# A change to a kernel

A Trainium2 kernel in Tile for eight cores. Each change is traced through the code before it is run; then its result is given, and at the end why.

## The reference

~~~python
import jax, jax.numpy as jnp
from jax import lax
import numpy as np
D_MODEL = 2048
BATCH = 1
SEQ = 256
DEPTH = 1
HEAD_DIM = 128
N_HEADS_MOBA = D_MODEL // (2 * HEAD_DIM)
N_HEADS_FOX = D_MODEL // (2 * HEAD_DIM)
MOBA_WIDTH = N_HEADS_MOBA * HEAD_DIM
FOX_WIDTH = N_HEADS_FOX * HEAD_DIM
MOBA_BLOCK = 256
MOBA_TOPK = 3
MOBA_Q_CHUNK = 64
FOX_Q_BLOCK = 128
D_FF = 4 * D_MODEL
RMS_EPS = 1e-6
IN_WIDTHS = (MOBA_WIDTH, MOBA_WIDTH, MOBA_WIDTH,
             FOX_WIDTH, FOX_WIDTH, FOX_WIDTH,
             N_HEADS_FOX,
             D_MODEL, D_MODEL)
D_IN = sum(IN_WIDTHS)
kernel_name = "moba_fox_gated_hybrid_layer"
def rms_norm(x, g):
    xf = x.astype(jnp.float32)
    y = xf * lax.rsqrt(jnp.mean(xf * xf, axis=-1, keepdims=True) + RMS_EPS)
    return (y * g.astype(jnp.float32)).astype(x.dtype)
def split_heads(t, n_heads):
    b, s, _ = t.shape
    return t.reshape(b, s, n_heads, HEAD_DIM).transpose(0, 2, 1, 3)
def merge_heads(t):
    b, h, s, d = t.shape
    return t.transpose(0, 2, 1, 3).reshape(b, s, h * d)
def to_chunks(a, c):
    a = a.reshape(a.shape[:2] + (a.shape[2] // c, c) + a.shape[3:])
    return jnp.moveaxis(a, 2, 0)
def from_chunks(a):
    a = jnp.moveaxis(a, 0, 2)
    return a.reshape(a.shape[:2] + (a.shape[2] * a.shape[3],) + a.shape[4:])
def alibi_slopes(n_heads):
    return jnp.exp2(-8.0 * jnp.arange(1, n_heads + 1, dtype=jnp.float32) / n_heads)
def moba_attention(q, k, v):
    b, h, s, d = q.shape
    s_pad = -(-s // MOBA_BLOCK) * MOBA_BLOCK
    pad = ((0, 0), (0, 0), (0, s_pad - s), (0, 0))
    q, k, v = jnp.pad(q, pad), jnp.pad(k, pad), jnp.pad(v, pad)
    nb = s_pad // MOBA_BLOCK
    n_sel = min(MOBA_TOPK, nb)
    scale = HEAD_DIM ** -0.5
    slopes = alibi_slopes(h)[None, :, None]
    kb = k.reshape(b, h, nb, MOBA_BLOCK, d)
    vb = v.reshape(b, h, nb, MOBA_BLOCK, d)
    kmean = jnp.mean(kb.astype(jnp.float32), axis=3)
    gate = jnp.einsum('bhtd,bhnd->bhtn', q.astype(jnp.float32), kmean)
    q_blk = jnp.arange(s_pad) // MOBA_BLOCK
    past = jnp.arange(nb)[None, :] < q_blk[:, None]
    gate = jnp.where(past, gate, -jnp.inf)
    top_vals, sel = lax.top_k(gate, n_sel)
    valid = jnp.isfinite(top_vals)
    bi = jnp.arange(b)[:, None, None, None]
    hi = jnp.arange(h)[None, :, None, None]
    blk_off = jnp.arange(MOBA_BLOCK)
    def chunk(args):
        ci, qc, selc, validc = args
        q_pos = ci * MOBA_Q_CHUNK + jnp.arange(MOBA_Q_CHUNK)
        own = (ci * MOBA_Q_CHUNK) // MOBA_BLOCK
        k_own = lax.dynamic_index_in_dim(kb, own, axis=2, keepdims=False)
        v_own = lax.dynamic_index_in_dim(vb, own, axis=2, keepdims=False)
        dist_own = (q_pos[:, None] - (own * MOBA_BLOCK + blk_off)[None, :])
        s_own = jnp.einsum('bhcd,bhsd->bhcs', qc, k_own).astype(jnp.float32) * scale
        s_own = s_own - slopes[..., None] * jnp.abs(dist_own).astype(jnp.float32)
        s_own = jnp.where(dist_own >= 0, s_own, -jnp.inf)
        k_sel = kb[bi, hi, selc]
        v_sel = vb[bi, hi, selc]
        s_sel = jnp.einsum('bhcd,bhcjsd->bhcjs', qc, k_sel).astype(jnp.float32) * scale
        sel_pos = selc[..., None] * MOBA_BLOCK + blk_off
        dist_sel = jnp.abs(q_pos[None, None, :, None, None] - sel_pos).astype(jnp.float32)
        s_sel = s_sel - slopes[..., None, None] * dist_sel
        s_sel = jnp.where(validc[..., None], s_sel, -jnp.inf)
        c, j = selc.shape[2], selc.shape[3]
        scores = jnp.concatenate([s_sel.reshape(b, h, c, j * MOBA_BLOCK), s_own], axis=-1)
        p = jax.nn.softmax(scores, axis=-1).astype(v.dtype)
        p_sel = p[..., :j * MOBA_BLOCK].reshape(b, h, c, j, MOBA_BLOCK)
        p_own = p[..., j * MOBA_BLOCK:]
        return (jnp.einsum('bhcjs,bhcjsd->bhcd', p_sel, v_sel)
                + jnp.einsum('bhcs,bhsd->bhcd', p_own, v_own))
    nc = s_pad // MOBA_Q_CHUNK
    out = lax.map(chunk, (jnp.arange(nc), to_chunks(q, MOBA_Q_CHUNK),
                          to_chunks(sel, MOBA_Q_CHUNK), to_chunks(valid, MOBA_Q_CHUNK)))
    return from_chunks(out)[:, :, :s]
def forgetting_attention(q, k, v, f_logit, b_forget):
    b, h, s, d = q.shape
    scale = HEAD_DIM ** -0.5
    log_f = jax.nn.log_sigmoid(f_logit.astype(jnp.float32) + b_forget.astype(jnp.float32))
    c = jnp.cumsum(log_f, axis=1).transpose(0, 2, 1)
    key_pos = jnp.arange(s)
    def chunk(args):
        ci, qc, cq = args
        sc = jnp.einsum('bhcd,bhsd->bhcs', qc, k).astype(jnp.float32) * scale
        sc = sc + cq[..., None] - c[:, :, None, :]
        q_pos = ci * FOX_Q_BLOCK + jnp.arange(FOX_Q_BLOCK)
        sc = jnp.where(q_pos[:, None] >= key_pos[None, :], sc, -jnp.inf)
        p = jax.nn.softmax(sc, axis=-1).astype(v.dtype)
        return jnp.einsum('bhcs,bhsd->bhcd', p, v)
    nc = s // FOX_Q_BLOCK
    cq = c.reshape(b, h, nc, FOX_Q_BLOCK).transpose(2, 0, 1, 3)
    out = lax.map(chunk, (jnp.arange(nc), to_chunks(q, FOX_Q_BLOCK), cq))
    return from_chunks(out)
def setup_float32(seed: int = 0) -> dict:
    key = jax.random.key(0)
    ks = jax.random.split(key, 11)
    f32 = jnp.float32
    def normal(k, shape, scale):
        return jax.random.normal(k, shape, f32) * scale
    return {
        "x": normal(ks[0], (BATCH, SEQ, D_MODEL), 1.0),
        "norm_mix_g": 1.0 + normal(ks[1], (D_MODEL,), 0.02),
        "w_in": normal(ks[2], (D_MODEL, D_IN), D_MODEL ** -0.5),
        "b_forget": 2.0 + normal(ks[3], (N_HEADS_FOX,), 0.5),
        "w_proj_a": normal(ks[4], (MOBA_WIDTH, D_MODEL), MOBA_WIDTH ** -0.5),
        "w_proj_b": normal(ks[5], (FOX_WIDTH, D_MODEL), FOX_WIDTH ** -0.5),
        "w_out": normal(ks[6], (D_MODEL, D_MODEL), D_MODEL ** -0.5),
        "norm_mlp_g": 1.0 + normal(ks[7], (D_MODEL,), 0.02),
        "w_up": normal(ks[8], (D_MODEL, D_FF), D_MODEL ** -0.5),
        "w_down": normal(ks[9], (D_FF, D_MODEL), D_FF ** -0.5),
        "norm_final_g": 1.0 + normal(ks[10], (D_MODEL,), 0.02),
    }
def reference_float32(x, norm_mix_g, w_in, b_forget, w_proj_a, w_proj_b, w_out,
              norm_mlp_g, w_up, w_down, norm_final_g):
    split_idx = list(np.cumsum(IN_WIDTHS)[:-1])
    for _ in range(DEPTH):
        hn = rms_norm(x, norm_mix_g)
        z = hn @ w_in
        q_a, k_a, v_a, q_b, k_b, v_b, f_logit, g_a, g_b = jnp.split(z, split_idx, axis=-1)
        a = moba_attention(split_heads(q_a, N_HEADS_MOBA), split_heads(k_a, N_HEADS_MOBA),
                           split_heads(v_a, N_HEADS_MOBA))
        bfx = forgetting_attention(split_heads(q_b, N_HEADS_FOX), split_heads(k_b, N_HEADS_FOX),
                                   split_heads(v_b, N_HEADS_FOX), f_logit, b_forget)
        a = merge_heads(a) @ w_proj_a
        bfx = merge_heads(bfx) @ w_proj_b
        merged = jax.nn.sigmoid(g_a) * a + jax.nn.sigmoid(g_b) * bfx
        x = x + merged @ w_out
        hm = rms_norm(x, norm_mlp_g)
        x = x + jnp.square(jax.nn.relu(hm @ w_up)) @ w_down
    return rms_norm(x, norm_final_g)
_drawn_inputs = setup_float32
def setup_float32(seed=0):
    import zlib
    import numpy as np
    out = dict(_drawn_inputs(seed))
    spreads = {}
    factors = {'norm_mix_g': 5.752, 'norm_mlp_g': 3.209, 'norm_final_g': 2.87}
    for name, (base, spread) in spreads.items():
        noise = np.random.default_rng([zlib.crc32(name.encode()), seed]).standard_normal(out[name].shape)
        drawn = base * np.exp(spread * noise) if base else spread * noise
        out[name] = __import__('jax').numpy.asarray(drawn.astype(out[name].dtype))
    for name, factor in factors.items():
        out[name] = (out[name] * factor).astype(out[name].dtype)
    return out
def setup_inputs():
    return {k: jnp.asarray(v).astype(jnp.bfloat16) for k, v in setup_float32(0).items()}
def reference(**inputs):
    out = reference_float32(**{k: v.astype(jnp.float32) for k, v in inputs.items()})
    return jax.tree.map(lambda v: v.astype(jnp.bfloat16), out)
~~~

## The kernel

This version passes the check below. Parts that the changes do not touch are left out, as marked.

~~~python
import contextlib
import numpy as np
import ml_dtypes
from concourse import mybir, bass
BF = mybir.dt.bfloat16
F32 = mybir.dt.float32
F32R = mybir.dt.float32r
ALU = mybir.AluOpType
ACT = mybir.ActivationFunctionType
AX = mybir.AxisListType
D = 2048
KT = 16
EPS = 1e-6
SCALE = 128.0 ** -0.5
NEG = -1e30
ALL = ("core_a", "core_b", "hbm")
def input_shard_spec():
    return {
        "w_proj_a": (None, ALL),
        "w_proj_b": (None, ALL),
        "w_out": (None, ALL),
        "norm_mlp_g": (ALL,),
        "w_up": (None, ALL),
        "w_down": (ALL, None),
    }
def _consts():
    bf = ml_dtypes.bfloat16
    pick = np.eye(8).astype(bf)
    par = np.zeros((8, 4), np.float32)
    for c in range(8):
        if c < 4:
            par[c, 0] = 2.0 ** -(2 * c + 1)
            par[c, 1] = 2.0 ** -(2 * c + 2)
        else:
            par[c, 2] = -1.0
            par[c, 3] = -1.0
    return pick, par.astype(bf)
def kernel(tc, ins, outs):
    nc = tc.nc
    x = ins["x"]
    w_in = ins["w_in"]
    out = outs[0]
    pick_np, par_np = _consts()
    pick_d = nc.inline_tensor(pick_np, name="c_pick")
    par_d = nc.inline_tensor(par_np, name="c_par")
    V, S, T = nc.vector, nc.scalar, nc.tensor
    with (
        tc.sbuf_pool(name="w", bufs=1) as wp,
        tc.sbuf_pool(name="act", bufs=1) as ap,
        tc.sbuf_pool(name="tmp", bufs=2) as tp,
        tc.psum_pool(name="ps", bufs=8) as pp,
        tc.manual_schedule(engines={mybir.EngineType.PE, mybir.EngineType.DVE, mybir.EngineType.Activation, mybir.EngineType.SP}),
    ):
        def bank(name):
            return pp.tile([128, 512], F32, name=name, tag="ps")
        queued = []
        held = {}
        def wait_for(inst, name, why):
            tc.add_manual_dep(inst, name, mybir.DependencyInfo(mybir.DependencyClass.Sync, mybir.DependencyReason.DATA), reason=why)
        def mark(name, i):
            for inst in held.get(name, ()):
                wait_for(inst, i.ins.name, "exchange first")
        def load(dst, src, after=None, small=False):
            i = nc.sync.dma_start(out=dst, in_=src, allow_slow_non_contiguous=True)
            if small:
                return
            depth = 7 if len(queued) < 18 else 4
            if len(queued) >= depth:
                wait_for(i.ins, queued[-depth].name, "bounded load queue")
            if after:
                held.setdefault(after, []).append(i.ins)
            queued.append(i.ins)
        early = ap.tile([128, 384], BF, name="early")
        ones = ap.tile([128, 128], BF, name="ones")
        identr = ap.tile([128, 128], F32R, name="identr")
        pick = ap.tile([128, 8], BF, name="pick")
        par = ap.tile([128, 6], F32, name="par")
        prow = ap.tile([128, 6], BF, name="prow")
        gst = ap.tile([128, 128], BF, name="gst")
        g_my = ap.tile([128, 128], BF, name="g_my")
        g_mlp = ap.tile([128, 128], BF, name="g_mlp")
        g3 = ap.tile([128, 256], BF, name="g3")
        g3d = ap.tile([128, 8, 16], BF, name="g3d")
        x_sb = ap.tile([128, 2, D // 2], BF, name="x_sb")
        x_my = ap.tile([128, 256], BF, name="x_my")
        x_own = ap.tile([128, 2, 256], BF, name="x_own")
        xT = ap.tile([128, 8, 256], BF, name="xT")
        xm_src = ap.tile([128, 274], BF, name="xm_src")
        xm_all = ap.tile([128, 8, 274], BF, name="xm_all")
        wq = wp.tile([128, KT, 770], BF, name="wq", tag="wA")
        wg = wp.tile([128, KT, 2, 256], BF, name="wg", tag="wB")
        wpa = wp.tile([128, 8, 256], BF, name="wpa")
        wpb = wp.tile([128, 8, 256], BF, name="wpb")
        wo = wp.tile([128, KT, 256], BF, name="wo")
        wu = wp.tile([128, KT, 1024], BF, name="wu")
        ident = early[:, 0:128]
        tri = early[:, 128:256]
        mask = early[:, 256:384]
        P = nc.gpsimd
# ... lines 100 to 109 left out
        warm = ap.tile([128, 256], BF, name="warm")
        V.memset(warm[:], 1.0)
        epsb = ap.tile([128, 1], F32, name="epsb")
        V.memset(epsb[:], EPS)
        pid_dve = nc.vector.partition_id()
        w3 = w_in[:, :].rearrange("(k p) n -> p k n", p=128)
        xv = x[0, :, :].rearrange("(h p) d -> p h d", p=128)
        def load_x(c, halves=(0, 1)):
            hs = slice(halves[0], halves[-1] + 1)
            load(x_sb[:, hs, c * 512:(c + 1) * 512], xv[:, hs, c * 512:(c + 1) * 512], small=len(halves) == 1)
        def load_w(c, js, after=None):
            ks = slice(4 * c, 4 * c + 4)
            for j in js:
                load(wq[:, ks, j * 256:(j + 1) * 256], w3[:, ks, bass.ds(qoff + j * 1024, 256)], after)
# ... lines 124 to 131 left out
        pid_sp = nc.sync.partition_id()
# ... lines 133 to 165 left out
        wdA = wp.tile([128, 6, D], BF, name="wdA", tag="wA")
        wdB = wp.tile([128, 2, D], BF, name="wdB", tag="wB")
        wd = [wdA[:, f, :] for f in range(6)] + [wdB[:, f, :] for f in range(2)]
        for n in range(4):
            ns = slice(n * 512, n * 512 + 512)
            for c in range(0, 6, 2):
                load(wdA[:, c:c + 2, ns], wd3[:, c:c + 2, ns])
            load(wdB[:, :, ns], wd3[:, 6:8, ns])
        load(pick[:], pick_d[bass.ds(pid_sp, 1), :].broadcast_to([128, 8]), small=True)
        load(g3[:], ins["norm_final_g"][bass.ds(pid_sp * 256, 256)].unsqueeze(0).broadcast_to([128, 256]), small=True)
        load(g3d[:], ins["norm_final_g"][:].rearrange("(j c) -> j c", c=256)[:, 240:256].unsqueeze(0).broadcast_to([128, 8, 16]), small=True)
        groups = [list(range(8))]
        o_src = [ap.tile([128, 256], BF, name=f"o_src{h}") for h in range(2)]
        o_all = [ap.tile([128, 8, 256], BF, name=f"o_all{h}", tag=f"fo{h}") for h in range(2)]
        m_src = [ap.tile([128, 256], BF, name=f"m_src{h}") for h in range(2)]
        m_all = ap.tile([128, 8, 256], BF, name="m_all")
        m_half = [ap.tile([128, 8, 128], BF, name=f"m_half{t}") for t in range(2)]
        x2_src = [ap.tile([128, 256], BF, name=f"x2_src{h}") for h in range(2)]
        x2_half = [[ap.tile([128, 8, 128], BF, name=f"x2_half{h}{t}") for t in range(2)] for h in range(2)]
        xr_src = [ap.tile([128, 256], BF, name=f"xr_src{h}") for h in range(2)]
        st = ap.tile([128, 2], F32, name="st")
        st_all = ap.tile([128, 8, 2], F32, name="st_all")
        rs_src0 = ap.tile([128, 8, 256], BF, name="rsh_src")
        rs_own0 = ap.tile([128, 8, 256], BF, name="rsh_own")
        widths = (128, 64, 48)
        rs_src = [ap.tile([128, 8, w], BF, name=f"rs_src{n}") for n, w in enumerate(widths)]
        rs_own = [ap.tile([128, 8, w], BF, name=f"rs_own{n}") for n, w in enumerate(widths)]
        dr_src = [ap.tile([128, 64], BF, name=f"dr_src{n}") for n in range(2)]
        dr_all = [ap.tile([128, 8, 64], BF, name=f"dr_all{n}") for n in range(2)]
        f_src = [ap.tile([128, w // 2], F32, name=f"f_src{h}") for h, w in enumerate((260, 244))]
        f_all = [ap.tile([128, 8, w // 2], F32, name=f"f_all{h}") for h, w in enumerate((260, 244))]
        fb_src = [t[:].bitcast(BF) for t in f_src]
        fb_all = [t[:].bitcast(BF) for t in f_all]
        shared1 = [xm_all] + o_all + [m_all] + m_half + x2_half[0] + x2_half[1]
        shared2 = [st_all, rs_own0] + rs_own + dr_all + f_all
        with contextlib.ExitStack() as second:
            first = contextlib.ExitStack()
            cc = first.enter_context(tc.collective(replica_groups=groups, shared_outs=[t[:] for t in shared1], sems=10))
            sem_i = [0]
            def gather(dst, src):
                s = cc.sems[sem_i[0]]
                sem_i[0] += 1
                inc = cc.remote_dma_broadcast_einops(dst, src, remote_sem=s, repeat="R p f -> S p R f")
                cc.wait_inc(s, inc, acquire=[dst])
            def a2a(dst, src):
                s = cc.sems[sem_i[0]]
                sem_i[0] += 1
                inc = cc.remote_dma_broadcast_einops(dst, src, remote_sem=s, rearrange="R p S f -> S p R f")
                cc.wait_inc(s, inc, acquire=[dst])
            wps = bank("wps")
            for _ in range(10):
                T.matmul(wps[:, 0:256], lhsT=warm[:, 0:128], rhs=warm[:], start=True, stop=True)
            gT = ap.tile([128, 16], F32, name="gT")
            def gain_cols():
                gps = bank("gps")
                gpsb = gps[:].bitcast(BF)
                T.transpose(gpsb[:, 0:16], gst[0:16, :], early[0:16, 0:16])
                V.tensor_copy(gT[:], gpsb[:, 0:16])
            xm4 = xm_all[:].rearrange("p (h r) f -> p r h f", h=2)
            def xt(kk):
                if kk < 8:
                    return xT[:, kk, :].rearrange("p (h n) -> p h n", h=2)
                a = kk % 2
                return xm4[:, (kk - 8) // 2, :, a * 128:(a + 1) * 128]
            q_ps, k_ps = bank("q_ps"), bank("k_ps")
            v_ps = [bank("v_ps0"), bank("v_ps1")]
            ss = ap.tile([128, 2, 2], F32, name="ss")
# ... lines 233 to 246 left out
            def x_squares(c):
                for h in range(2):
                    sq = tp.tile([128, 512], BF, name="sq")
                    S.activation(sq[:], x_sb[:, h, c * 512:(c + 1) * 512], ACT.Square, accum_out=ss[:, h, c:c + 1])
            def x_chunk(c):
                x_tiles(4 * c)
                x_tiles(4 * c + 2)
                x_squares(c)
            def q_mm(kk, j):
                ps = (q_ps, k_ps)[j]
                for t in range(2):
                    o = j * 256 + t * 128
                    T.matmul(ps[:, t * 256:(t + 1) * 256].rearrange("p (h n) -> p h n", h=2), lhsT=wq[:, kk, o:o + 128], rhs=xt(kk),
                             start=kk == 0 and t == 0, stop=kk == KT - 1, skip_group_check=True)
            def v_mm(kk):
                w = 256 if kk < 4 else 258
                for h in range(2):
                    T.matmul(v_ps[h][:, 0:w], lhsT=xt(kk)[:, h, :], rhs=wq[:, kk, 512:512 + w],
                             start=kk == 0, stop=kk == KT - 1, skip_group_check=True)
            def f_mm(kk):
                for h in range(2):
                    T.matmul(v_ps[h][:, 256:258], lhsT=xt(kk)[:, h, :], rhs=wq[:, kk, 768:770],
                             start=False, stop=False, skip_group_check=True)
            def q_chunk(c):
                for j in range(2):
                    for i in range(4):
                        q_mm(4 * c + i, j)
                        if c == 2 and j == 0:
                            f_mm(i)
            def v_chunk(c):
                for kk in range(4 * c, 4 * c + 4):
                    v_mm(kk)
            ssm = ap.tile([128, 1], F32, name="ssm")
            gown = ap.tile([128, 2], F32, name="gown")
            gT2 = ap.tile([128, 2], F32, name="gT2")
            x_tiles(0)
            x_tiles(2)
            for j in range(2):
                for kk in range(4):
                    q_mm(kk, j)
                if j == 0:
# ... lines 288 to 295 left out
                    sqm = tp.tile([128, 256], BF, name="sqm")
# ... lines 297 to 304 left out
            rstd = ap.tile([128, 2], F32, name="rstd")
            sst = ap.tile([128, 2], F32, name="sst")
            ssr = ap.tile([128, 2], F32, name="ssr")
# ... lines 308 to 315 left out
            rq = ap.tile([128, 2], F32, name="rq")
            rqr = ap.tile([128, 2], F32R, name="rqr")
# ... lines 318 to 333 left out
            rbc = ap.tile([128, 256], F32, name="rbc")
# ... lines 335 to 340 left out
            tg = [[ap.tile([128, 256], F32, name=f"tg{h}{j}") for j in range(2)] for h in range(2)]
# ... lines 342 to 352 left out
            def fill(n):
                for _ in range(n):
                    next(steps, None)
            def gate_out(j, h):
                V.tensor_tensor(tg[h][j][:].rearrange("p (a b) -> p a b", b=128), g_ps[j, h][:, 0:256].rearrange("p (a b) -> p a b", b=128),
                                rbc[:, h * 128:(h + 1) * 128].unsqueeze(1).broadcast_to([128, 2, 128]), ALU.mult)
                S.activation(tg[h][j][:], tg[h][j][:], ACT.Tanh, scale=0.5 / SCALE ** 0.5)
            q4 = q_ps[:].rearrange("p (t h n) -> p t h n", t=2, h=2)
            k4 = k_ps[:].rearrange("p (t h n) -> p t h n", t=2, h=2)
            qT = ap.tile([128, 2, 2, 128], F32R, name="qT")
            kT = ap.tile([128, 2, 2, 128], F32R, name="kT")
            z = ap.tile([128, 2, 2], F32, name="z")
            za = ap.tile([128, 2, 2], F32, name="za")
            lt = ap.tile([128, 2, 2], F32, name="lt")
            lf = ap.tile([128, 2, 2], BF, name="lf")
            vt = ap.tile([128, 2, 256], BF, name="vt")
# ... lines 369 to 382 left out
            pr = [ap.tile([128, 2, 256], BF, name=f"pr{h}") for h in range(2)]
            pT = [ap.tile([128, 2, 2, 128], BF, name=f"pT{h}") for h in range(2)]
            def bcast(t, h, hd):
                return t[:, h, hd:hd + 1].broadcast_to([128, 128])
# ... lines 387 to 389 left out
            nb0 = ap.tile([128, 2, 128], F32, name="nb0")
            nb1 = ap.tile([128, 2, 256], F32, name="nb1")
            def decays():
                for b in range(2):
                    for hd in range(2):
                        T.matmul(c4[:, b, hd, :], lhsT=bcast(lf, b, hd), rhs=tri, start=True, stop=True)
            def bias0():
                V.tensor_tensor(nb0[:], c4[:, 0, :, :], mask2, ALU.add)
                S.activation(nb1[:, :, 0:128], c4[:, 0, :, :], ACT.Copy)
            def bias1():
                for hd in range(2):
                    V.scalar_tensor_tensor(nb1[:, hd, 128:256], c4[:, 1, hd, :], nb1[:, hd, 127:128], mask, ALU.add, ALU.add)
            def scores(h):
                n = 128 * (h + 1)
                for hd in range(2):
                    T.matmul(s3[h][:, hd, 0:n], lhsT=qT[:, hd, h, :], rhs=kT[:, hd, 0:h + 1, :].rearrange("p a b -> p (a b)"),
                             start=True, stop=True)
            def softmax(h):
                n = 128 * (h + 1)
                lg = tp.tile([128, 2, 256], F32, name="lg")
                mx = tp.tile([128, 2], F32, name="mx")
                sm = tp.tile([128, 2], F32, name="sm")
# ... lines 412 to 416 left out
            def normalize(h, sm):
                n = 128 * (h + 1)
                V.reciprocal(sm[:], sm[:])
                for hd in range(2):
                    V.tensor_scalar(pr[h][:, hd, 0:n], pr[h][:, hd, 0:n], sm[:, hd:hd + 1], 0.5, ALU.mult, ALU.mult)
# ... lines 422 to 432 left out
            def pv(h):
                o_ps = bank("o_ps")
                for hd in range(2):
                    for j in range(h + 1):
                        T.matmul(o_ps[:, hd * 128:(hd + 1) * 128], lhsT=vt[:, j, hd * 128:(hd + 1) * 128], rhs=pT[h][:, hd, j, :],
                                 start=j == 0, stop=j == h)
                mark(f"o_src{h}", V.tensor_copy(o_src[h][:], o_ps[:, 0:256]))
                gather(o_all[h][:], o_src[h][:])
            def proj(h):
                p_ps = [[bank(f"p_ps{ab}{t}") for t in range(2)] for ab in range(2)]
                o4 = o_all[h][:].rearrange("p r (a b) -> p (r a) b", b=128)
                tt = [tp.tile([128, 256], F32, name=f"tt{ab}") for ab in range(2)]
# ... lines 445 to 489 left out
            x2r = [ap.tile([128, 2, 128], BF, name=f"x2r{h}") for h in range(2)]
# ... lines 491 to 507 left out
            def own_rows(h):
                xt_ps = bank("xt_ps")
                xtb = xt_ps[:].bitcast(BF)
                for t in range(2):
                    T.transpose(xtb[:, t * 128:(t + 1) * 128], x2r[h][:, t, :], ident)
                V.tensor_copy(xr_src[h][:], xtb[:, 0:256])
                sq = tp.tile([128, 256], BF, name="sq3")
                S.activation(sq[:], xr_src[h][:], ACT.Square, accum_out=st[:, h:h + 1])
            u = [ap.tile([128, 8, 128], BF, name=f"u{h}") for h in range(2)]
            h_ps = {}
            def up(fq, h, k0=0, k1=KT):
                if k0 == 0:
                    h_ps[fq, h] = bank("h_ps")
                ps = h_ps[fq, h]
                for i in range(k0, k1):
                    a, r = i // 8, i % 8
                    for f in range(2):
                        ff = fq * 2 + f
                        T.matmul(ps[:, f * 128:(f + 1) * 128], lhsT=wu[:, 2 * r + a, ff * 128:(ff + 1) * 128],
                                 rhs=x2_half[h][a][:, r, :],
                                 start=i == 0 and f == 0, stop=i == KT - 1, skip_group_check=True)
                if k1 == KT:
                    hr = tp.tile([128, 256], BF, name="hr")
                    S.activation(hr[:], ps[:, 0:256], ACT.Relu)
                    V.tensor_tensor(u[h][:, fq * 2:fq * 2 + 2, :].rearrange("p a b -> p (a b)"), hr[:], hr[:], ALU.mult)
            up(0, 0)
            first.close()
            cc = second.enter_context(tc.collective(replica_groups=groups, shared_outs=[t[:] for t in shared2], sems=11))
# ... lines 536 to 539 left out
            for fq in range(1, 4):
                for h in range(2):
                    up(fq, h)
                if fq == 1:
                    gather(st_all[:], st[:])
            xq = [ap.tile([128, 256], (F32, BF)[h], name=f"xq{h}") for h in range(2)]
            xqd = ap.tile([128, 8, 16], BF, name="xqd")
            eq = ap.tile([128, 2], F32, name="eq")
            def own_scale():
                qs = tp.tile([128, 2], F32, name="qs")
                q = tp.tile([128, 2], F32, name="q")
                V.tensor_reduce(qs[:], st_all[:].rearrange("p r h -> p h r"), axis=AX.X, op=ALU.add)
                V.tensor_scalar(q[:], qs[:], 1.0 / D, EPS, ALU.mult, ALU.add)
                V.scalar_tensor_tensor(eq[:], q[:], EPS, q[:], ALU.mult, ALU.mult)
                for h in range(2):
                    V.tensor_scalar_mul(xq[h][:], xr_src[h][:], q[:, h:h + 1])
            def own_direct():
                V.tensor_tensor(xqd[:], xq[1][:, 240:256].unsqueeze(1).broadcast_to([128, 8, 16]),
                                pick[:].unsqueeze(2).broadcast_to([128, 8, 16]), ALU.mult)
            wd4 = [w.rearrange("p (j c) -> p j c", c=256) for w in wd]
            started = []
            def start_down():
                d_ps = bank("d_ps")
                for ff in range(2):
                    T.matmul(d_ps[:], lhsT=u[1][:, ff, :], rhs=wd4[ff][:, :, 0:64], start=ff == 0, stop=False)
                started.append(d_ps)
            def down0(n, mid=None):
                d_ps = bank("d_ps")
                for ff in range(8):
                    T.matmul(d_ps[:], lhsT=u[0][:, ff, :], rhs=wd[ff][:, n * 512:(n + 1) * 512], start=ff == 0, stop=ff == 7)
                    if mid and ff == 5:
                        mid()
                dst = rs_src0[:, 2 * n:2 * n + 2, :].rearrange("p j c -> p (j c)")
                if n % 2:
                    S.activation(dst, d_ps[:], ACT.Copy)
                else:
                    V.tensor_copy(dst, d_ps[:])
                if n == 3:
                    a2a(rs_own0[:], rs_src0[:])
            def down1(c0, c1, j0=0, j1=8):
                nj, w = j1 - j0, c1 - c0
                d_ps = started.pop() if c0 == 0 else bank("d_ps")
                ps = d_ps[:, 0:nj * w]
                for ff in range(2 if c0 == 0 else 0, 8):
                    T.matmul(ps, lhsT=u[1][:, ff, :], rhs=wd4[ff][:, j0:j1, c0:c1], start=ff == 0, stop=ff == 7)
                return ps
            def evac(n, o, w, ps):
                S.activation(rs_src[n][:, :, o:o + w], ps.rearrange("p (j c) -> p j c", c=w), ACT.Copy)
            def direct(i):
                ps = down1(240, 256, 4 * i, 4 * i + 4)
                V.tensor_tensor(dr_src[i][:], ps, xqd[:, 4 * i:4 * i + 4, :].rearrange("p j c -> p (j c)"), ALU.add)
                gather(dr_all[i][:], dr_src[i][:])
            def tree(h, own, cs, fs, zi):
                w = own.shape[2]
                a4 = tp.tile([128, 4, w], BF, name="a4")
                a2 = tp.tile([128, 2, w], BF, name="a2")
                y = tp.tile([128, w], F32, name="y0")
                V.tensor_tensor(a4[:], own[:, 0:4, :], own[:, 4:8, :], ALU.add)
                V.tensor_tensor(a2[:], a4[:, 0:2, :], a4[:, 2:4, :], ALU.add)
                V.tensor_tensor(y[:], a2[:, 0, :], xq[h][:, cs], ALU.add)
                V.tensor_tensor(y[:], y[:], a2[:, 1, :], ALU.add)
                pack(h, y[:], cs, fs, zi)
            def pack(h, y, cs, fs, zi):
                sq = tp.tile([128, 128], BF, name="sq4")
                S.activation(sq[:, 0:cs.stop - cs.start], y, ACT.Square, accum_out=f_src[h][:, zi:zi + 1])
                V.tensor_tensor(fb_src[h][:, fs], y, g3[:, cs], ALU.mult)
            def sum_senders(ps, own):
                for r in range(8):
                    T.matmul(ps, lhsT=ident, rhs=own[:, r, :], start=r == 0, stop=r == 7)
            def inv_rms(z, bias):
                r3 = tp.tile([128, 1], F32, name="r3")
                S.activation(r3[:], z, ACT.Ln, scale=1.0 / D, bias=bias)
                S.activation(r3[:], r3[:], ACT.Exp, scale=-0.5)
                return r3
            ov = [out[0, h * 128:(h + 1) * 128, :].rearrange("p (j c) -> p j c", c=256) for h in range(2)]
            for n in range(4):
                down0(n, mid=start_down if n == 3 else None)
                if n == 0:
                    own_scale()
            evac(0, 0, 64, down1(0, 64))
            evac(0, 64, 64, down1(64, 128))
            a2a(rs_own[0][:], rs_src[0][:])
            own_direct()
            tree(0, rs_own0[:, :, 0:128], slice(0, 128), slice(0, 128), 128)
            gather(f_all[0][:, :, 0:64], f_src[0][:, 0:64])
            tree(0, rs_own0[:, :, 128:256], slice(128, 256), slice(128, 256), 129)
            gather(f_all[0][:, :, 64:130], f_src[0][:, 64:130])
            evac(1, 0, 64, down1(128, 192))
            a2a(rs_own[1][:], rs_src[1][:])
            tree(1, rs_own[0][:], slice(0, 128), slice(0, 128), 64)
            gather(f_all[1][:, :, 0:65], f_src[1][:, 0:65])
            evac(2, 0, 32, down1(192, 224))
            evac(2, 32, 16, down1(224, 240))
            a2a(rs_own[2][:], rs_src[2][:])
            direct(0)
            direct(1)
            fo = [ap.tile([128, 8, 256], BF, name=f"fo{h}", tag=f"fo{h}") for h in range(2)]
            zs = tp.tile([128, 1], F32, name="zs")
            V.tensor_reduce(zs[:], f_all[0][:, :, 128:130], axis=AX.XY, op=ALU.add)
            r3 = inv_rms(zs[:], eq[:, 0:1])
            V.tensor_scalar_mul(fo[0][:], fb_all[0][:, :, 0:256], r3[:])
            nc.sync.dma_start(out=ov[0], in_=fo[0][:])
            y_ps = bank("y_ps")
            for n, o, w in ((1, 0, 64), (2, 64, 48)):
                T.matmul(y_ps[:, o:o + w], lhsT=ident, rhs=xq[1][:, 128 + o:128 + o + w], start=True, stop=False)
                for r in range(8):
                    T.matmul(y_ps[:, o:o + w], lhsT=ident, rhs=rs_own[n][:, r, :], start=False, stop=r == 7)
            pack(1, y_ps[:, 0:112], slice(128, 240), slice(130, 242), 121)
            gather(f_all[1][:, :, 65:122], f_src[1][:, 65:122])
            yd = [bank("yd0"), bank("yd1")]
            sd = tp.tile([128, 2], F32, name="sd")
            for i in range(2):
                sum_senders(yd[i][:, 0:64], dr_all[i])
                sq = tp.tile([128, 64], BF, name="sq5")
                S.activation(sq[:], yd[i][:, 0:64], ACT.Square, accum_out=sd[:, i:i + 1])
            z3 = tp.tile([128, 3], F32, name="z3")
            V.tensor_reduce(z3[:, 0:1], f_all[1][:, :, 64:65], axis=AX.XY, op=ALU.add)
            V.tensor_reduce(z3[:, 1:2], sd[:], axis=AX.X, op=ALU.add)
            V.tensor_reduce(z3[:, 2:3], f_all[1][:, :, 121:122], axis=AX.XY, op=ALU.add)
            zt = tp.tile([128, 1], F32, name="zt")
            V.tensor_reduce(zt[:], z3[:], axis=AX.X, op=ALU.add)
            r3 = inv_rms(zt[:], eq[:, 1:2])
            for i in range(2):
                js = slice(4 * i, 4 * i + 4)
                V.scalar_tensor_tensor(fo[1][:, js, 240:256], yd[i][:, 0:64].rearrange("p (j c) -> p j c", c=16), r3[:], g3d[:, js, :],
                                       ALU.mult, ALU.mult)
                V.tensor_scalar_mul(fo[1][:, js, 128:240], fb_all[1][:, js, 130:242], r3[:])
                if i == 0:
                    V.tensor_scalar_mul(fo[1][:, js, 0:128], fb_all[1][:, js, 0:128], r3[:])
                else:
                    S.activation(fo[1][:, js, 0:128], fb_all[1][:, js, 0:128], ACT.Copy, scale=r3[:])
                (nc.sync, nc.scalar)[i].dma_start(out=ov[1][:, js, :], in_=fo[1][:, js, :])
~~~

## The check

Each version is built for the chip and then run in the instruction-level simulator with its race detector on. The run must end, and the outputs must be finite and agree with the reference within bounds. A version can fail by a data race, a semaphore race, a deadlock, NaN or inf, wrong values, a read of memory that it has not written, or a refusal by the build. The simulator fills memory that was never written with NaN and refuses most reads of bytes that still belong to an earlier tile. Tile gives a tile its slot at its first write; tiles of one tag take their slots in the order in which the code first writes them, while other ready work may be reordered; a deadlock over slots is found when the kernel is built.

## Change 1, to the kernel above

~~~diff
--- before.py
+++ after.py
@@ -25,7 +25,6 @@
     }
 def _consts():
     bf = ml_dtypes.bfloat16
-    pick = np.eye(8).astype(bf)
     par = np.zeros((8, 4), np.float32)
     for c in range(8):
         if c < 4:
@@ -34,14 +33,13 @@
         else:
             par[c, 2] = -1.0
             par[c, 3] = -1.0
-    return pick, par.astype(bf)
+    return par.astype(bf)
 def kernel(tc, ins, outs):
     nc = tc.nc
     x = ins["x"]
     w_in = ins["w_in"]
     out = outs[0]
-    pick_np, par_np = _consts()
-    pick_d = nc.inline_tensor(pick_np, name="c_pick")
+    par_np = _consts()
     par_d = nc.inline_tensor(par_np, name="c_par")
     V, S, T = nc.vector, nc.scalar, nc.tensor
     with (
@@ -73,20 +71,19 @@
         early = ap.tile([128, 384], BF, name="early")
         ones = ap.tile([128, 128], BF, name="ones")
         identr = ap.tile([128, 128], F32R, name="identr")
-        pick = ap.tile([128, 8], BF, name="pick")
         par = ap.tile([128, 6], F32, name="par")
         prow = ap.tile([128, 6], BF, name="prow")
         gst = ap.tile([128, 128], BF, name="gst")
         g_my = ap.tile([128, 128], BF, name="g_my")
         g_mlp = ap.tile([128, 128], BF, name="g_mlp")
-        g3 = ap.tile([128, 256], BF, name="g3")
-        g3d = ap.tile([128, 8, 16], BF, name="g3d")
+        g3 = ap.tile([128, 288], BF, name="g3")
+        g3d = ap.tile([128, 256], BF, name="g3d")
         x_sb = ap.tile([128, 2, D // 2], BF, name="x_sb")
         x_my = ap.tile([128, 256], BF, name="x_my")
         x_own = ap.tile([128, 2, 256], BF, name="x_own")
         xT = ap.tile([128, 8, 256], BF, name="xT")
         xm_src = ap.tile([128, 274], BF, name="xm_src")
-        xm_all = ap.tile([128, 8, 274], BF, name="xm_all")
+        xm_all = ap.tile([128, 8, 274], BF, name="xm_all", tag="xq1")
         wq = wp.tile([128, KT, 770], BF, name="wq", tag="wA")
         wg = wp.tile([128, KT, 2, 256], BF, name="wg", tag="wB")
         wpa = wp.tile([128, 8, 256], BF, name="wpa")
@@ -171,33 +168,34 @@
             for c in range(0, 6, 2):
                 load(wdA[:, c:c + 2, ns], wd3[:, c:c + 2, ns])
             load(wdB[:, :, ns], wd3[:, 6:8, ns])
-        load(pick[:], pick_d[bass.ds(pid_sp, 1), :].broadcast_to([128, 8]), small=True)
-        load(g3[:], ins["norm_final_g"][bass.ds(pid_sp * 256, 256)].unsqueeze(0).broadcast_to([128, 256]), small=True)
-        load(g3d[:], ins["norm_final_g"][:].rearrange("(j c) -> j c", c=256)[:, 240:256].unsqueeze(0).broadcast_to([128, 8, 16]), small=True)
+        gf = ins["norm_final_g"]
+        load(g3[:, 0:192].rearrange("p (n c) -> p n c", c=64),
+             gf[0:1536].rearrange("(n c) -> n c", c=512)[:, bass.ds(pid_sp * 64, 64)].unsqueeze(0).broadcast_to([128, 3, 64]), small=True)
+        load(g3[:, 192:224], gf[bass.ds(pid_sp * 32 + 1536, 32)].unsqueeze(0).broadcast_to([128, 32]), small=True)
+        load(g3[:, 224:288], gf[bass.ds(pid_sp * 64 + 1536, 64)].unsqueeze(0).broadcast_to([128, 64]), small=True)
+        load(g3d[:], gf[1792:2048].unsqueeze(0).broadcast_to([128, 256]), small=True)
         groups = [list(range(8))]
         o_src = [ap.tile([128, 256], BF, name=f"o_src{h}") for h in range(2)]
         o_all = [ap.tile([128, 8, 256], BF, name=f"o_all{h}", tag=f"fo{h}") for h in range(2)]
         m_src = [ap.tile([128, 256], BF, name=f"m_src{h}") for h in range(2)]
-        m_all = ap.tile([128, 8, 256], BF, name="m_all")
+        m_all = ap.tile([128, 8, 256], BF, name="m_all", tag="xq0")
         m_half = [ap.tile([128, 8, 128], BF, name=f"m_half{t}") for t in range(2)]
         x2_src = [ap.tile([128, 256], BF, name=f"x2_src{h}") for h in range(2)]
         x2_half = [[ap.tile([128, 8, 128], BF, name=f"x2_half{h}{t}") for t in range(2)] for h in range(2)]
         xr_src = [ap.tile([128, 256], BF, name=f"xr_src{h}") for h in range(2)]
         st = ap.tile([128, 2], F32, name="st")
         st_all = ap.tile([128, 8, 2], F32, name="st_all")
-        rs_src0 = ap.tile([128, 8, 256], BF, name="rsh_src")
-        rs_own0 = ap.tile([128, 8, 256], BF, name="rsh_own")
-        widths = (128, 64, 48)
+        widths = (192, 64, 64, 64, 64, 32)
         rs_src = [ap.tile([128, 8, w], BF, name=f"rs_src{n}") for n, w in enumerate(widths)]
         rs_own = [ap.tile([128, 8, w], BF, name=f"rs_own{n}") for n, w in enumerate(widths)]
-        dr_src = [ap.tile([128, 64], BF, name=f"dr_src{n}") for n in range(2)]
-        dr_all = [ap.tile([128, 8, 64], BF, name=f"dr_all{n}") for n in range(2)]
-        f_src = [ap.tile([128, w // 2], F32, name=f"f_src{h}") for h, w in enumerate((260, 244))]
-        f_all = [ap.tile([128, 8, w // 2], F32, name=f"f_all{h}") for h, w in enumerate((260, 244))]
+        dr_src = [ap.tile([128, 128], BF, name=f"dr_src{n}") for n in range(2)]
+        dr_all = [ap.tile([128, 8, 128], BF, name=f"dr_all{n}") for n in range(2)]
+        f_src = [ap.tile([128, w], F32, name=f"f_src{h}") for h, w in enumerate((130, 115))]
+        f_all = [ap.tile([128, 8, w], F32, name=f"f_all{h}") for h, w in enumerate((130, 115))]
         fb_src = [t[:].bitcast(BF) for t in f_src]
         fb_all = [t[:].bitcast(BF) for t in f_all]
         shared1 = [xm_all] + o_all + [m_all] + m_half + x2_half[0] + x2_half[1]
-        shared2 = [st_all, rs_own0] + rs_own + dr_all + f_all
+        shared2 = [st_all] + rs_own + dr_all + f_all
         with contextlib.ExitStack() as second:
             first = contextlib.ExitStack()
             cc = first.enter_context(tc.collective(replica_groups=groups, shared_outs=[t[:] for t in shared1], sems=10))
@@ -532,7 +530,7 @@
                     V.tensor_tensor(u[h][:, fq * 2:fq * 2 + 2, :].rearrange("p a b -> p (a b)"), hr[:], hr[:], ALU.mult)
             up(0, 0)
             first.close()
-            cc = second.enter_context(tc.collective(replica_groups=groups, shared_outs=[t[:] for t in shared2], sems=11))
+            cc = second.enter_context(tc.collective(replica_groups=groups, shared_outs=[t[:] for t in shared2], sems=14))
             sem_i[0] = 0
             up(0, 1)
             own_rows(0)
@@ -542,9 +540,10 @@
                     up(fq, h)
                 if fq == 1:
                     gather(st_all[:], st[:])
-            xq = [ap.tile([128, 256], (F32, BF)[h], name=f"xq{h}") for h in range(2)]
-            xqd = ap.tile([128, 8, 16], BF, name="xqd")
+            xq = [ap.tile([128, 2048 + (0, 144)[h]], BF, name=f"xq{h}", tag=f"xq{h}") for h in range(2)]
             eq = ap.tile([128, 2], F32, name="eq")
+            for h in range(2):
+                V.memset(xq[h][:, 0:2048], 0.0)
             def own_scale():
                 qs = tp.tile([128, 2], F32, name="qs")
                 q = tp.tile([128, 2], F32, name="q")
@@ -552,120 +551,108 @@
                 V.tensor_scalar(q[:], qs[:], 1.0 / D, EPS, ALU.mult, ALU.add)
                 V.scalar_tensor_tensor(eq[:], q[:], EPS, q[:], ALU.mult, ALU.mult)
                 for h in range(2):
-                    V.tensor_scalar_mul(xq[h][:], xr_src[h][:], q[:, h:h + 1])
-            def own_direct():
-                V.tensor_tensor(xqd[:], xq[1][:, 240:256].unsqueeze(1).broadcast_to([128, 8, 16]),
-                                pick[:].unsqueeze(2).broadcast_to([128, 8, 16]), ALU.mult)
-            wd4 = [w.rearrange("p (j c) -> p j c", c=256) for w in wd]
+                    V.tensor_scalar_mul(xq[h][:, bass.ds(pid_dve * 256, 256)], xr_src[h][:], q[:, h:h + 1])
             started = []
+            def down(h, c0, w, mid=None):
+                d_ps = started.pop() if (h, c0) == (1, 0) else bank("d_ps")
+                for ff in range(2 if (h, c0) == (1, 0) else 0, 8):
+                    T.matmul(d_ps[:, 0:w], lhsT=u[h][:, ff, :], rhs=wd[ff][:, c0:c0 + w], start=ff == 0, stop=ff == 7)
+                    if mid and ff == 5:
+                        mid()
+                return d_ps[:, 0:w]
             def start_down():
                 d_ps = bank("d_ps")
                 for ff in range(2):
-                    T.matmul(d_ps[:], lhsT=u[1][:, ff, :], rhs=wd4[ff][:, :, 0:64], start=ff == 0, stop=False)
+                    T.matmul(d_ps[:], lhsT=u[1][:, ff, :], rhs=wd[ff][:, 0:512], start=ff == 0, stop=False)
                 started.append(d_ps)
-            def down0(n, mid=None):
-                d_ps = bank("d_ps")
-                for ff in range(8):
-                    T.matmul(d_ps[:], lhsT=u[0][:, ff, :], rhs=wd[ff][:, n * 512:(n + 1) * 512], start=ff == 0, stop=ff == 7)
-                    if mid and ff == 5:
-                        mid()
-                dst = rs_src0[:, 2 * n:2 * n + 2, :].rearrange("p j c -> p (j c)")
-                if n % 2:
-                    S.activation(dst, d_ps[:], ACT.Copy)
-                else:
-                    V.tensor_copy(dst, d_ps[:])
-                if n == 3:
-                    a2a(rs_own0[:], rs_src0[:])
-            def down1(c0, c1, j0=0, j1=8):
-                nj, w = j1 - j0, c1 - c0
-                d_ps = started.pop() if c0 == 0 else bank("d_ps")
-                ps = d_ps[:, 0:nj * w]
-                for ff in range(2 if c0 == 0 else 0, 8):
-                    T.matmul(ps, lhsT=u[1][:, ff, :], rhs=wd4[ff][:, j0:j1, c0:c1], start=ff == 0, stop=ff == 7)
-                return ps
-            def evac(n, o, w, ps):
-                S.activation(rs_src[n][:, :, o:o + w], ps.rearrange("p (j c) -> p j c", c=w), ACT.Copy)
-            def direct(i):
-                ps = down1(240, 256, 4 * i, 4 * i + 4)
-                V.tensor_tensor(dr_src[i][:], ps, xqd[:, 4 * i:4 * i + 4, :].rearrange("p j c -> p (j c)"), ALU.add)
-                gather(dr_all[i][:], dr_src[i][:])
-            def tree(h, own, cs, fs, zi):
-                w = own.shape[2]
-                a4 = tp.tile([128, 4, w], BF, name="a4")
-                a2 = tp.tile([128, 2, w], BF, name="a2")
-                y = tp.tile([128, w], F32, name="y0")
-                V.tensor_tensor(a4[:], own[:, 0:4, :], own[:, 4:8, :], ALU.add)
-                V.tensor_tensor(a2[:], a4[:, 0:2, :], a4[:, 2:4, :], ALU.add)
-                V.tensor_tensor(y[:], a2[:, 0, :], xq[h][:, cs], ALU.add)
-                V.tensor_tensor(y[:], y[:], a2[:, 1, :], ALU.add)
-                pack(h, y[:], cs, fs, zi)
-            def pack(h, y, cs, fs, zi):
-                sq = tp.tile([128, 128], BF, name="sq4")
-                S.activation(sq[:, 0:cs.stop - cs.start], y, ACT.Square, accum_out=f_src[h][:, zi:zi + 1])
-                V.tensor_tensor(fb_src[h][:, fs], y, g3[:, cs], ALU.mult)
-            def sum_senders(ps, own):
-                for r in range(8):
-                    T.matmul(ps, lhsT=ident, rhs=own[:, r, :], start=r == 0, stop=r == 7)
+            def evac(h, c0, w, ps, dst):
+                xs = xq[h][:, c0:c0 + w]
+                if len(dst.shape) == 3:
+                    ps, xs = (t.rearrange("p (j c) -> p j c", j=8) for t in (ps, xs))
+                V.tensor_tensor(dst, ps, xs, ALU.add)
+            def deal(i):
+                a2a(rs_own[i][:], rs_src[i][:])
+            def tree(i, h, g0, f0, zi):
+                w = widths[i]
+                own = rs_own[i]
+                a4 = tp.tile([128, 4, 192], BF, name="a4")
+                a2 = tp.tile([128, 2, 192], BF, name="a2")
+                y = tp.tile([128, 192], F32, name="y0")
+                V.tensor_tensor(a4[:, :, 0:w], own[:, 0:4, :], own[:, 4:8, :], ALU.add)
+                V.tensor_tensor(a2[:, :, 0:w], a4[:, 0:2, 0:w], a4[:, 2:4, 0:w], ALU.add)
+                V.tensor_tensor(y[:, 0:w], a2[:, 0, 0:w], a2[:, 1, 0:w], ALU.add)
+                pack(h, y[:, 0:w], w, g0, f0, zi)
+            def pack(h, y, w, g0, f0, zi):
+                sq = tp.tile([128, 192], BF, name="sq4")
+                S.activation(sq[:, 0:w], y, ACT.Square, accum_out=f_src[h][:, zi:zi + 1])
+                V.tensor_tensor(fb_src[h][:, f0:f0 + w], y, g3[:, g0:g0 + w], ALU.mult)
+            def spread(h, a, b):
+                gather(f_all[h][:, :, a:b], f_src[h][:, a:b])
             def inv_rms(z, bias):
                 r3 = tp.tile([128, 1], F32, name="r3")
                 S.activation(r3[:], z, ACT.Ln, scale=1.0 / D, bias=bias)
                 S.activation(r3[:], r3[:], ACT.Exp, scale=-0.5)
                 return r3
-            ov = [out[0, h * 128:(h + 1) * 128, :].rearrange("p (j c) -> p j c", c=256) for h in range(2)]
-            for n in range(4):
-                down0(n, mid=start_down if n == 3 else None)
-                if n == 0:
-                    own_scale()
-            evac(0, 0, 64, down1(0, 64))
-            evac(0, 64, 64, down1(64, 128))
-            a2a(rs_own[0][:], rs_src[0][:])
-            own_direct()
-            tree(0, rs_own0[:, :, 0:128], slice(0, 128), slice(0, 128), 128)
-            gather(f_all[0][:, :, 0:64], f_src[0][:, 0:64])
-            tree(0, rs_own0[:, :, 128:256], slice(128, 256), slice(128, 256), 129)
-            gather(f_all[0][:, :, 64:130], f_src[0][:, 64:130])
-            evac(1, 0, 64, down1(128, 192))
-            a2a(rs_own[1][:], rs_src[1][:])
-            tree(1, rs_own[0][:], slice(0, 128), slice(0, 128), 64)
-            gather(f_all[1][:, :, 0:65], f_src[1][:, 0:65])
-            evac(2, 0, 32, down1(192, 224))
-            evac(2, 32, 16, down1(224, 240))
-            a2a(rs_own[2][:], rs_src[2][:])
-            direct(0)
-            direct(1)
-            fo = [ap.tile([128, 8, 256], BF, name=f"fo{h}", tag=f"fo{h}") for h in range(2)]
-            zs = tp.tile([128, 1], F32, name="zs")
-            V.tensor_reduce(zs[:], f_all[0][:, :, 128:130], axis=AX.XY, op=ALU.add)
-            r3 = inv_rms(zs[:], eq[:, 0:1])
-            V.tensor_scalar_mul(fo[0][:], fb_all[0][:, :, 0:256], r3[:])
-            nc.sync.dma_start(out=ov[0], in_=fo[0][:])
+            own_scale()
+            for n in range(3):
+                evac(0, n * 512, 512, down(0, n * 512, 512), rs_src[0][:, :, n * 64:n * 64 + 64])
+            deal(0)
+            evac(0, 1536, 512, down(0, 1536, 512, start_down), rs_src[1][:])
+            deal(1)
+            tree(0, 0, 0, 0, 96)
+            spread(0, 0, 97)
+            evac(1, 0, 512, down(1, 0, 512), rs_src[2][:])
+            deal(2)
+            tree(1, 0, 224, 194, 129)
+            spread(0, 97, 130)
+            evac(1, 512, 512, down(1, 512, 512), rs_src[3][:])
+            deal(3)
+            tree(2, 1, 0, 0, 64)
+            fo = [ap.tile([128, D], BF, name=f"fo{h}", tag=f"fo{h}") for h in range(2)]
+            fo4 = [t[:].rearrange("p (n r c) -> p r n c", n=4, r=8) for t in fo]
+            zs = tp.tile([128, 2], F32, name="zs")
+            V.tensor_reduce(zs[:, 0:1], f_all[0][:, :, 96:97], axis=AX.XY, op=ALU.add)
+            V.tensor_reduce(zs[:, 1:2], f_all[0][:, :, 129:130], axis=AX.XY, op=ALU.add)
+            zt = tp.tile([128, 1], F32, name="zt")
+            V.tensor_reduce(zt[:], zs[:], axis=AX.X, op=ALU.add)
+            r3 = inv_rms(zt[:], eq[:, 0:1])
+            S.activation(fo4[0][:, :, 0:3, :], fb_all[0][:, :, 0:192].rearrange("p r (n c) -> p r n c", c=64), ACT.Copy, scale=r3[:])
+            S.activation(fo4[0][:, :, 3, :], fb_all[0][:, :, 194:258], ACT.Copy, scale=r3[:])
+            nc.sync.dma_start(out=out[0, 0:128, :], in_=fo[0][:])
+            tree(3, 1, 64, 64, 65)
+            spread(1, 0, 66)
+            evac(1, 1024, 512, down(1, 1024, 512), rs_src[4][:])
+            deal(4)
+            evac(1, 1536, 256, down(1, 1536, 256), rs_src[5][:])
+            deal(5)
+            for i in range(2):
+                c0 = 1792 + i * 128
+                evac(1, c0, 128, down(1, c0, 128), dr_src[i][:])
+                gather(dr_all[i][:], dr_src[i][:])
+            def sum_senders(ps, own):
+                for r in range(8):
+                    T.matmul(ps, lhsT=ident, rhs=own[:, r, :], start=r == 0, stop=r == 7)
             y_ps = bank("y_ps")
-            for n, o, w in ((1, 0, 64), (2, 64, 48)):
-                T.matmul(y_ps[:, o:o + w], lhsT=ident, rhs=xq[1][:, 128 + o:128 + o + w], start=True, stop=False)
-                for r in range(8):
-                    T.matmul(y_ps[:, o:o + w], lhsT=ident, rhs=rs_own[n][:, r, :], start=False, stop=r == 7)
-            pack(1, y_ps[:, 0:112], slice(128, 240), slice(130, 242), 121)
-            gather(f_all[1][:, :, 65:122], f_src[1][:, 65:122])
+            sum_senders(y_ps[:, 0:64], rs_own[4])
+            sum_senders(y_ps[:, 64:96], rs_own[5])
+            pack(1, y_ps[:, 0:96], 96, 128, 132, 114)
+            spread(1, 66, 115)
             yd = [bank("yd0"), bank("yd1")]
-            sd = tp.tile([128, 2], F32, name="sd")
+            z4 = tp.tile([128, 4], F32, name="z4")
             for i in range(2):
-                sum_senders(yd[i][:, 0:64], dr_all[i])
-                sq = tp.tile([128, 64], BF, name="sq5")
-                S.activation(sq[:], yd[i][:, 0:64], ACT.Square, accum_out=sd[:, i:i + 1])
-            z3 = tp.tile([128, 3], F32, name="z3")
-            V.tensor_reduce(z3[:, 0:1], f_all[1][:, :, 64:65], axis=AX.XY, op=ALU.add)
-            V.tensor_reduce(z3[:, 1:2], sd[:], axis=AX.X, op=ALU.add)
-            V.tensor_reduce(z3[:, 2:3], f_all[1][:, :, 121:122], axis=AX.XY, op=ALU.add)
+                sum_senders(yd[i][:, 0:128], dr_all[i])
+                sq = tp.tile([128, 128], BF, name="sq5")
+                S.activation(sq[:], yd[i][:, 0:128], ACT.Square, accum_out=z4[:, i:i + 1])
+            V.tensor_reduce(z4[:, 2:3], f_all[1][:, :, 64:66], axis=AX.XY, op=ALU.add)
+            V.tensor_reduce(z4[:, 3:4], f_all[1][:, :, 114:115], axis=AX.XY, op=ALU.add)
             zt = tp.tile([128, 1], F32, name="zt")
-            V.tensor_reduce(zt[:], z3[:], axis=AX.X, op=ALU.add)
+            V.tensor_reduce(zt[:], z4[:], axis=AX.X, op=ALU.add)
             r3 = inv_rms(zt[:], eq[:, 1:2])
+            V.tensor_scalar_mul(fo4[1][:, :, 0:2, :], fb_all[1][:, :, 0:128].rearrange("p r (n c) -> p r n c", c=64), r3[:])
+            nc.sync.dma_start(out=out[0, 128:256, 0:1024], in_=fo[1][:, 0:1024])
+            S.activation(fo4[1][:, :, 2, :], fb_all[1][:, :, 132:196], ACT.Copy, scale=r3[:])
+            V.tensor_scalar_mul(fo[1][:, 1536:1792].rearrange("p (r c) -> p r c", r=8), fb_all[1][:, :, 196:228], r3[:])
             for i in range(2):
-                js = slice(4 * i, 4 * i + 4)
-                V.scalar_tensor_tensor(fo[1][:, js, 240:256], yd[i][:, 0:64].rearrange("p (j c) -> p j c", c=16), r3[:], g3d[:, js, :],
-                                       ALU.mult, ALU.mult)
-                V.tensor_scalar_mul(fo[1][:, js, 128:240], fb_all[1][:, js, 130:242], r3[:])
-                if i == 0:
-                    V.tensor_scalar_mul(fo[1][:, js, 0:128], fb_all[1][:, js, 0:128], r3[:])
-                else:
-                    S.activation(fo[1][:, js, 0:128], fb_all[1][:, js, 0:128], ACT.Copy, scale=r3[:])
-                (nc.sync, nc.scalar)[i].dma_start(out=ov[1][:, js, :], in_=fo[1][:, js, :])
+                cs = slice(1792 + i * 128, 1920 + i * 128)
+                V.scalar_tensor_tensor(fo[1][:, cs], yd[i][:, 0:128], r3[:], g3d[:, i * 128:i * 128 + 128], ALU.mult, ALU.mult)
+            nc.scalar.dma_start(out=out[0, 128:256, 1024:2048], in_=fo[1][:, 1024:2048])
~~~

### Trace

1. Hunks in order.
 - `pick`, `pick_d` and its tile go; `_consts` returns `par` alone.
 - `g3` becomes [128,288] and `g3d` [128,256].
 - `xm_all` takes tag `xq1`, `m_all` takes tag `xq0`.
 - The final-gain loads become four pieces.
 - `rs_src0`/`rs_own0` go; `widths` becomes six entries; `dr_*` widen to 128; `f_*` become 130 and 115 fp32. `shared2` follows.
 - The second collective asks for 14 semaphores.
 - `xq[h]` becomes a bf16 row of 2048 (2192 for h=1) in the new tags, zeroed, with `own_scale` writing a window at `pid_dve * 256`.
 - The tail is rewritten: `down`, `evac`, `deal`, `tree`, `pack`, `spread`, `fo4`, `z4`, output DMAs.

2. Removed names. `par_np = _consts()` matches the single return. `pick` and `xqd` fed only `own_direct`, which is gone. `wd4`, `down0`, `down1`, `direct`, `ov` and `rs_own0` have no remaining printed user.

3. Gain loads. `g3[:, 0:192]` takes `gf[0:1536]` as [3,512], window `pid_sp * 64`: core 7 reads 448..511 of each row, inside 512. `pid_sp * 32 + 1536` ends at 1792 for core 7, and `pid_sp * 64 + 1536` ends at 2048. `g3` is covered as 0:192, 192:224, 224:288, so all 288 columns are written. `g3d` takes 1792:2048, 256 values.

4. Tags. `xm_all` holds 8×274 = 2192 bf16, and `xq[1]` is 2048+144 = 2192; `m_all` and `xq[0]` are both 2048. Question: can the memset hit a slot whose old tile is still read? `V.memset(xq[h][:, 0:2048], 0.0)` follows every `up` and `first.close()` in code order. The printed `xm_all` reads are through `xt(kk)`; other readers of either tile lie in lines left out, which also precede the memset. The release of the old tile depends on all its accessors, and `gather` traffic into those tiles has to land before the local reads. No later printed use of `xm_all` or `m_all` exists, so nothing in `up` or afterwards can wait on the old tile behind the memset.

5. `xq` contents. All 2048 columns are zeroed, then `xq[h][:, bass.ds(pid_dve * 256, 256)]` is overwritten; core 7 writes 1792..2047. `evac` reads `xq[h][:, c0:c0 + w]` with c0+w at most 2048, so the extra 144 columns of `xq[1]` are never read. Each residual column is nonzero on exactly one core, so summing eight senders adds it once. The old tail used `pid_sp * 256` for the same ownership of final columns. Dynamic offset, memset and reader are all on DVE, through one tile, so the overlap is tracked. Does `xq[0]` in bf16 cost too much? `xr_src` is already bf16 and the old h=1 path already used a bf16 `xq`; the added roundings are a few parts in a thousand of a term.

6. Matmuls. `down(0, 1536, 512, start_down)` puts `start_down` in `mid`; it is called after ff=5, takes another bank and issues ff=0,1 with `start=ff == 0`. `down(1, 0, 512)` pops that bank and runs ff=2..7, ending with stop. The intervening ff=6,7 go to the first bank, so no `first_mm` clears the half-open group. 512 fp32 fill one bank exactly. With eight slots of `ps`, each `d_ps` is freed by its `evac`.

7. `evac`. `V.tensor_tensor(dst, ps, xs, ALU.add)` has one PSUM input and one SBUF input; the Trainium skill's PSUM page allows VectorE one tensor input from PSUM, and the output is bf16 in SBUF. For n=0,1,2, `ps` becomes [128,8,64] and fills `rs_src[0]` columns 0:64, 64:128, 128:192. `rs_src[5]` gets 256/8 = 32 columns. `dr_src[i][:]` is two-dimensional and takes 128 unsplit columns. Every `rs_src` byte is written before its `deal`.

8. Ownership of dealt columns. Destination j receives columns n·512 + j·64. `g3` for core j holds gf at the same n·512 + j·64; index 224 serves h=0's fourth chunk, and 192 serves the 1536 + j·32 piece. These agree.

9. Packed layout, h=0: `tree(0, 0, 0, 0, 96)` writes bf16 0:192, which is fp32 0:96, plus sum at 96; `spread(0, 0, 97)`. `tree(1, 0, 224, 194, 129)` writes bf16 194:258, fp32 97:129, sum at 129; `spread(0, 97, 130)`. Complete without overlap.
 h=1: trees 2 and 3 write bf16 0:64 and 64:128 (fp32 0:64) with sums at 64 and 65; `spread(1, 0, 66)`. `pack(1, y_ps[:, 0:96], 96, 128, 132, 114)` writes bf16 132:228 (fp32 66:114), sum at 114; `spread(1, 66, 115)`. The gains g3[128:224] are chunk 2 followed by the 32-wide piece, the same order as `y_ps` 0:64 and 64:96.

10. Semaphores in the second collective: `st_all` 1, deals 6, spreads 4, direct gathers 2, total 13, against 14. The old tail used 1 + 4 + 4 + 2 = 11 of 11, so the lines left out at 536 to 539 take none. Indices 0..12 are in range, each used once, so no wait shares increments; the fourteenth is idle and has no waiter.

11. Cycles across cores. `own_scale` now precedes all evacuations; it waits for `st_all`, which needs `own_rows`, earlier on every core. `tree(0)` waits for deal 0, whose sources are evacuations ahead of it on DVE. `tree(1)` waits for deal 1, evacuated earlier; `evac(1, 0, ...)` precedes deal 2, and `tree(2)` follows it. The `zs` reductions follow both h=0 spreads. Does any wait precede its own producer? Each one points backward in the same program on all cores, so no cycle forms. Slots in `tp` with two buffers: `zt` and `r3` are allocated twice each, the scratch tiles die inside `tree`/`pack`.

12. Output. `fo4` maps (n r c) with c=64, so rank r's chunk n lands at n·512 + r·64. For h=0, n=0:3 comes from bf16 0:192 and n=3 from 194:258. For h=1, n=0:2 from 0:128, n=2 from 132:196, 1536:1792 from 196:228 as r·32, and 1792:2048 from `yd`. Shapes [128,8,3,64] and [128,8,2,64] agree on both sides. The two h=1 DMAs cover 0:1024 and 1024:2048, each after its writers.

13. Sums of squares. h=0: columns 96 and 129 over eight ranks. h=1: `z4` columns 0,1 from `yd`, 2 from 64:66, 3 from 114; all four are written before the reduction. The `yd` sums are identical on all cores, so they need no gather. `yd` and `y_ps` are read by ScalarE and VectorE; the Trainium skill's PSUM page makes even two reads of a bank collide, and Tile's bank tracking orders such pairs within one tensor. In `y_ps` the second start comes after the first group is complete.

14. Space. Changes in bytes per partition: the old shared pair −8192, `rs_*` +7680, `dr_*` +2304, `f_*` −252, old `xq`/`xqd` −1792, gains and `pick` about +304, `tmp` scratch about +2600. Growth is near 2.6 KB. Partial tally of the printed tiles comes out around 210,000 of about 212,992, but hidden lines may also allocate, so the total cannot be formed. This is the least settled place.

15. Forecast. Column maps, packed offsets, semaphore counts and ordering close with numbers, and no certain fault appears. The riskiest new access is the `xq` memset in the reused collective tiles; it is closed by the release of the old tile, which depends on all its accessors, and these precede the memset in code order. Remaining doubt is SBUF room and lines left out. A pass is expected.

Verdict before the run: it passes the check (chance of passing: 77 in 100).

### Result

The version passed the check.

## Why change 1 passed

A near version gave wrong values:

~~~text
AssertionError: relative error 1.392710e-01 > 2e-2
assert 0.1392710496138815 < 0.02
~~~

From that version to this one:

~~~diff
--- before.py
+++ after.py
@@ -594,8 +594,7 @@
                 S.activation(r3[:], r3[:], ACT.Exp, scale=-0.5)
                 return r3
+            own_scale()
             for n in range(3):
                 evac(0, n * 512, 512, down(0, n * 512, 512), rs_src[0][:, :, n * 64:n * 64 + 64])
-                if n == 0:
-                    own_scale()
             deal(0)
             evac(0, 1536, 512, down(0, 1536, 512, start_down), rs_src[1][:])
~~~

The easiest place to break is the residual. It no longer joins at the receiver: `evac` adds `xq[h][:, c0:c0 + w]` at the sender, and only the owner's `pid_dve * 256` window, written by `own_scale()`, is nonzero. Each window must therefore be filled before the evacuation covering its columns, and one call placed ahead of the `for n in range(3)` loop does that. Rule, from the code: where Tile tracks the accesses, as here through one tile, a read returns what program order last wrote, here possibly the zeros of `V.memset(xq[h][:, 0:2048], 0.0)`.

In the near version `own_scale()` ran after the n=0 evacuation. That evacuation reads columns 0:512 of `xq[0]`, the windows of cores 0 and 1 (0:256 and 256:512), and got zeros there. Rows 0:128 lost the residual in 512 of 2048 columns, 65,536 of 524,288 outputs, and their sums of squares were off too. The reads were written and ordered, hence no NaN and no race, only `1.392710e-01 > 2e-2`. The differing lines hold only that move; the size of the error was not derived from them.

The before kernel also called `own_scale()` after its first `down0`, safely: `rs_src0` carried no residual, and `tree` added `xq[h][:, cs]` at the owner, later.

On a chip. No chip run of this version is shown, and a pass in the simulator leaves that open.

The trace in hindsight. The forecast was right. Steps 5 and 11 decide it together: step 5 places each residual once, and step 11 has "own_scale now precedes all evacuations". Step 11 used that order only to exclude a cycle, and step 15 named the memset of the reused tiles as riskiest instead. Step 2 has one false clause: `own_direct` wrote `xqd` and `direct` read it, so `xqd` did not feed only `own_direct`; both functions are gone, so nothing turns on it. Recounted: 13 semaphores of 14, packed columns 96, 97, 129, 66 and 114, and growth of 2,612 bytes per partition, padding not counted. Step 4 and the total that step 14 could not form rest on left-out lines; its tally of the printed tiles is not itemised. The result settles that the space fits and that the reused slots build and run cleanly in the simulator.

To carry over. When a change moves an addend from the receiver to the sender and fills it into a zeroed buffer, check that the fill precedes the first read in program order; otherwise the zeros give finite wrong values with no race.
